# A change to a kernel

A Trainium2 kernel in Tile. Each change is traced through the code before it is run; then its result is given, and at the end why.

## The reference

~~~python
import jax, jax.numpy as jnp
from jax import lax
import numpy as np
D_MODEL = 1024
BATCH = 1
SEQ = 1024
DEPTH = 1
D_MIX = D_MODEL
D_A = D_MIX // 2
D_B = D_MIX - D_A
HEAD_DIM = 64
N_GROUPS_A = D_A // HEAD_DIM
N_GROUPS_B = D_B // HEAD_DIM
K_SHORT = 3
K_CONFORMER = 31
K_FFN = 3
D_FF = 2816
D_IN = 3 * D_A + 2 * D_B
RMS_EPS = 1e-6
LN_EPS = 1e-5
kernel_name = "hybrid_shortconv_conformer_convffn_block"
def rmsnorm(x, g):
    xf = x.astype(jnp.float32)
    y = xf * lax.rsqrt(jnp.mean(xf * xf, axis=-1, keepdims=True) + RMS_EPS)
    return (y * g.astype(jnp.float32)).astype(x.dtype)
def layernorm(x, g, b):
    xf = x.astype(jnp.float32)
    mu = jnp.mean(xf, axis=-1, keepdims=True)
    var = jnp.mean(jnp.square(xf - mu), axis=-1, keepdims=True)
    y = (xf - mu) * lax.rsqrt(var + LN_EPS)
    return (y * g.astype(jnp.float32) + b.astype(jnp.float32)).astype(x.dtype)
def dwconv(x, w):
    k, c = w.shape
    rhs = w[:, None, :].astype(x.dtype)
    return lax.conv_general_dilated(
        x, rhs, window_strides=(1,), padding=[(k // 2, k // 2)],
        dimension_numbers=("NWC", "WIO", "NWC"), feature_group_count=c)
def setup_inputs(seed: int = 0) -> dict:
    key = jax.random.key(seed)
    ks = jax.random.split(key, 16)
    f32 = jnp.float32
    def nrm(k, shape, scale):
        return jax.random.normal(k, shape, f32) * scale
    return {
        "x": jax.random.normal(ks[0], (BATCH, SEQ, D_MODEL), f32),
        "norm_mix_g": 1.0 + nrm(ks[1], (DEPTH, D_MODEL), 0.05),
        "w_in": nrm(ks[2], (DEPTH, D_MODEL, D_IN), D_MODEL ** -0.5),
        "conv_a_w": nrm(ks[3], (DEPTH, K_SHORT, D_A), K_SHORT ** -0.5),
        "conv_b_w": nrm(ks[4], (DEPTH, K_CONFORMER, D_B), K_CONFORMER ** -0.5),
        "conv_b_b": nrm(ks[5], (DEPTH, D_B), 0.02),
        "ln_b_g": 1.0 + nrm(ks[6], (DEPTH, D_B), 0.05),
        "ln_b_b": nrm(ks[7], (DEPTH, D_B), 0.02),
        "w_out": nrm(ks[8], (DEPTH, D_MIX, D_MODEL), D_MIX ** -0.5),
        "norm_ffn_g": 1.0 + nrm(ks[9], (DEPTH, D_MODEL), 0.05),
        "w_gate": nrm(ks[10], (DEPTH, D_MODEL, D_FF), D_MODEL ** -0.5),
        "w_up": nrm(ks[11], (DEPTH, D_MODEL, D_FF), D_MODEL ** -0.5),
        "conv_ffn_w": nrm(ks[12], (DEPTH, K_FFN, D_FF), K_FFN ** -0.5),
        "w_down": nrm(ks[13], (DEPTH, D_FF, D_MODEL), D_FF ** -0.5),
        "norm_final_g": 1.0 + nrm(ks[14], (D_MODEL,), 0.05),
    }
def reference(x, norm_mix_g, w_in, conv_a_w, conv_b_w, conv_b_b, ln_b_g, ln_b_b,
              w_out, norm_ffn_g, w_gate, w_up, conv_ffn_w, w_down, norm_final_g):
    for l in range(DEPTH):
        h = rmsnorm(x, norm_mix_g[l])
        z = jnp.einsum("bsd,de->bse", h, w_in[l])
        a_h, a_bg, a_cg, b_val, b_gate = jnp.split(
            z, [D_A, 2 * D_A, 3 * D_A, 3 * D_A + D_B], axis=-1)
        y_a = a_bg * dwconv(a_cg * a_h, conv_a_w[l])
        u = b_val * jax.nn.sigmoid(b_gate)
        u = dwconv(u, conv_b_w[l]) + conv_b_b[l].astype(u.dtype)
        y_b = jax.nn.silu(layernorm(u, ln_b_g[l], ln_b_b[l]))
        y = jnp.concatenate([y_a, y_b], axis=-1)
        x = x + jnp.einsum("bse,ed->bsd", y, w_out[l])
        h = rmsnorm(x, norm_ffn_g[l])
        g = dwconv(jnp.einsum("bsd,df->bsf", h, w_gate[l]), conv_ffn_w[l])
        v = jnp.einsum("bsd,df->bsf", h, w_up[l])
        x = x + jnp.einsum("bsf,fd->bsd", jax.nn.silu(g) * v, w_down[l])
    return rmsnorm(x, norm_final_g)
_drawn_inputs = setup_inputs
def setup_inputs(seed=0):
    import zlib
    import numpy as np
    out = dict(_drawn_inputs(seed))
    spreads = {}
    factors = {'conv_b_b': 4.19, 'ln_b_b': 7.642}
    for name, (base, spread) in spreads.items():
        noise = np.random.default_rng([zlib.crc32(name.encode()), seed]).standard_normal(out[name].shape)
        drawn = base * np.exp(spread * noise) if base else spread * noise
        out[name] = __import__('jax').numpy.asarray(drawn.astype(out[name].dtype))
    for name, factor in factors.items():
        out[name] = (out[name] * factor).astype(out[name].dtype)
    return out
~~~

## The kernel

This version passes the check below.

~~~python
from contextlib import ExitStack
import concourse.bass as bass
import concourse.tile as tile
from concourse import mybir
from concourse._compat import with_exitstack
F32 = mybir.dt.float32
F32R = mybir.dt.float32r
AF = mybir.ActivationFunctionType
ALU = mybir.AluOpType
PSUM = bass.MemoryType.PSUM
P = 128
S = 1024
H = 512
D = 1024
KD = D // P
D_A = 512
NJ = D_A // P
NCT = 2560 // P
NF = 2816 // P
KC = 31
RMS_EPS = 1e-6
LN_EPS = 1e-5
CHUNKS = [3] * 6 + [4]
STARTS = [sum(CHUNKS[:i]) for i in range(len(CHUNKS))]
UPAD = 16
UW = S + 2 * UPAD
G_MIX, G_FFN, G_FIN = 0, 8, 16
W_A = 24
W_B = W_A + 3 * NJ
B_B = W_B + KC * NJ
LN_G = B_B + NJ
LN_B = LN_G + NJ
W_F = LN_B + NJ
NCONST = W_F + 3 * NF
@with_exitstack
def block_kernel(ctx: ExitStack, tc, xT, win, wout, wgate, wup, wdown, consts, outT):
    nc = tc.nc
    cpool = ctx.enter_context(tc.tile_pool(name="const", bufs=1))
    apool = ctx.enter_context(tc.tile_pool(name="arena", bufs=1))
    wraw = ctx.enter_context(tc.tile_pool(name="wraw", bufs=2))
    wspl = ctx.enter_context(tc.tile_pool(name="wspl", bufs=3))
    tmp = ctx.enter_context(tc.tile_pool(name="tmp", bufs=5))
    accp = ctx.enter_context(tc.tile_pool(name="accp", bufs=1))
    ps = ctx.enter_context(tc.tile_pool(name="ps", bufs=3, space=PSUM))
    psm = ctx.enter_context(tc.tile_pool(name="psm", bufs=2, space=PSUM))
    cst = cpool.tile([P, NCONST], F32, name="cst")
    ones = cpool.tile([P, P], F32, name="ones")
    eps_r = cpool.tile([P, 1], F32, name="eps_r")
    eps_l = cpool.tile([P, 1], F32, name="eps_l")
    R = [apool.tile([P, 8, H], F32R, name=f"r{i}") for i in range(6)]
    u = apool.tile([P, NJ * UW], F32, name="u")
    c = apool.tile([P, NJ * S], F32, name="c")
    rr = apool.tile([P, 2 * S], F32, name="rr")
    xa = apool.tile([P, 3 * S], F32, name="xa")
    h1 = [(R[0], R[1]), (R[2], R[3])]
    yA = [R[4], R[5]]
    yB = [R[0], R[1]]
    h2 = [(R[2], R[3]), (R[0], R[4])]
    ring = []
    for b in (R[5], R[1]):
        v = b.rearrange("p a t -> p (a t)").rearrange("p (s z t) -> p s z t", s=2, z=2)
        ring += [v[:, s] for s in range(2)]
    xs = [c.rearrange("p (k t) -> p k t", t=H), u[:, : 8 * H].rearrange("p (k t) -> p k t", t=H)]
    xr = [xa[:, i * S : i * S + S] for i in range(3)]
    xr += [rr[:, i * S : i * S + S] for i in range(2)]
    xr += [u[:, i * UW : i * UW + S] for i in range(3)]
    r1, rsq = rr[:, :S], rr[:, S:]
    r2 = c[:, :S]
    def f32(ap):
        return ap.bitcast(F32)
    def col(i):
        return cst[:, i : i + 1]
    def half(ap, h):
        return ap[:, h * H : h * H + H]
    def scratch(name):
        return tmp.tile([P, S], F32, tag="t", name=name)
    def psum():
        return ps.tile([P, S], F32, tag="mm", name="mm")
    def urgent():
        return tc.high_priority(offset=3000)
    order = []
    for j in range(NJ):
        order += [("in", 16 + j), ("in", 12 + j)]
    for j in range(NJ):
        order += [("in", j), ("in", 8 + j), ("in", 4 + j)]
    N_IN = len(order)
    order += [("out", 0, dp) for dp in range(4)]
    order += 2 * [("out", 1, dp) for dp in range(4)]
    N_OUT = len(order)
    ffn_idx, down_idx = {}, {}
    def add_ff(f):
        ffn_idx[f] = (len(order), len(order) + 1)
        order.extend([("g", f), ("u", f)])
    add_ff(0)
    for ci, n in enumerate(CHUNKS):
        last = ci == len(CHUNKS) - 1
        for f in range(STARTS[ci] + 1, STARTS[ci] + n):
            add_ff(f)
        if not last:
            add_ff(STARTS[ci + 1])
        for rep in range(2 if last else 1):
            for dp in range(4):
                down_idx[(ci, rep, dp)] = len(order)
                order.append(("d", STARTS[ci], n, dp))
    def w_src(key):
        if key[0] == "in":
            return win[key[1]]
        if key[0] == "out":
            return wout[key[1], key[2]]
        if key[0] == "d":
            return wdown[key[3], :, key[1] : key[1] + key[2]]
        return (wgate if key[0] == "g" else wup)[key[1]]
    prepped = {}
    def prep(idx):
        key = order[idx]
        down = key[0] == "d"
        n = key[2] * 256 if down else D
        raw = wraw.tile([P, D], F32, tag="raw", name=f"raw{idx}")
        hi = wspl.tile([P, D], F32R, tag="whi", name=f"whi{idx}")
        lo = wspl.tile([P, D], F32R, tag="wlo", name=f"wlo{idx}")
        eng = nc.gpsimd if 2 <= idx < N_OUT else nc.vector
        src = w_src(key)
        dst = raw[:, :n]
        if down:
            nc.sync.dma_start(dst.rearrange("p (f c) -> p f c", c=256), src)
        else:
            nc.sync.dma_start(dst, src)
        nc.scalar.activation(hi[:, :n], dst, AF.Copy)
        eng.tensor_tensor(out=lo[:, :n], in0=dst, in1=f32(hi[:, :n]), op=ALU.subtract)
        pat = "p (f c m) -> p f c m" if down else "p (k m) -> p k m"
        kw = dict(c=2, m=P) if down else dict(m=P)
        prepped[idx] = tuple(t[:, :n].rearrange(pat, **kw) for t in (hi, lo))
    nprep = [0]
    def get(idx, ahead=2):
        while nprep[0] <= min(idx + ahead, len(order) - 1):
            prep(nprep[0])
            nprep[0] += 1
        return prepped[idx]
    def mm3(out, whi, wlo, hi, lo, first, last):
        nc.tensor.matmul(out, whi, hi, start=first, stop=False)
        nc.tensor.matmul(out, whi, lo, start=False, stop=False)
        nc.tensor.matmul(out, wlo, hi, start=False, stop=last)
    def mm_half(pt, w, acts, h):
        for k in range(KD):
            mm3(half(pt, h), w[0][:, k, :], w[1][:, k, :], *acts(h, k), k == 0, k == KD - 1)
    def mm_both(outs, ws, acts):
        n = len(ws)
        for k, (wh, wl) in enumerate(ws):
            a = [acts(h, k) for h in range(2)]
            for w, z, s0, s1 in ((wh, 0, k == 0, False), (wh, 1, False, False), (wl, 0, False, k == n - 1)):
                for h in range(2):
                    nc.tensor.matmul(outs[h], w, a[h][z], start=s0, stop=s1)
    def mm_tile(idx, acts):
        whi, wlo = get(idx)
        pt = psum()
        mm_both([half(pt, 0), half(pt, 1)], [(whi[:, k, :], wlo[:, k, :]) for k in range(KD)], acts)
        return pt
    def mean_rstd(parts, out, eps, n):
        m = psm.tile([P, H], F32, tag="sm", name="mean")
        for i, a in enumerate(parts):
            nc.tensor.matmul(m, ones, a, start=i == 0, stop=i == len(parts) - 1)
        st = scratch("std")
        nc.scalar.activation(st[:, :H], m, AF.Sqrt, bias=eps, scale=1.0 / n)
        nc.vector.reciprocal(out, st[:, :H])
    def a1(h, k):
        return h1[h][0][:, k, :], h1[h][1][:, k, :]
    def a2(h, k):
        return h2[h][0][:, k, :], h2[h][1][:, k, :]
    nc.vector.memset(eps_r, RMS_EPS)
    nc.vector.memset(eps_l, LN_EPS)
    nc.vector.memset(ones, 1.0)
    warm = cpool.tile([P, 1], F32, name="warm")
    nc.scalar.activation(warm, eps_r, AF.Sqrt)
    nc.sync.dma_start(xs[0][:, 0, :], xT[0, :, 0])
    nc.gpsimd.dma_start(cst, consts)
    def load_h1(h, k):
        hi, lo = h1[h]
        x = xs[h][:, k, :]
        nc.scalar.activation(hi[:, k, :], x, AF.Copy, scale=col(G_MIX + k))
        nc.vector.scalar_tensor_tensor(lo[:, k, :], x, col(G_MIX + k), f32(hi[:, k, :]), ALU.mult, ALU.subtract)
    acc1 = [None, None]
    def sq_h1(h, k):
        x = xs[h][:, k, :]
        if k == 0:
            acc1[h] = scratch(f"acc{h}")
            nc.gpsimd.tensor_tensor(out=acc1[h][:, :H], in0=x, in1=x, op=ALU.mult)
        else:
            sq = scratch("sq")
            nc.scalar.activation(sq[:, :H], x, AF.Square)
            nc.gpsimd.tensor_tensor(out=acc1[h][:, :H], in0=acc1[h][:, :H], in1=sq[:, :H], op=ALU.add)
    def stat_h1(h):
        r = half(r1, h)
        mean_rstd([acc1[h][:, :H]], r, eps_r, D)
        nc.gpsimd.tensor_tensor(out=half(rsq, h), in0=r, in1=r, op=ALU.mult)
    w0 = get(0, 0)
    nc.sync.dma_start(xs[0][:, 1, :], xT[0, :, 1])
    for q in range(1, 4):
        nc.sync.dma_start(xs[0][:, 2 * q : 2 * q + 2, :], xT[0, :, 2 * q : 2 * q + 2])
    for k in range(KD):
        load_h1(0, k)
    w1 = get(1, 0)
    for q in range(2):
        nc.sync.dma_start(xs[1][:, 4 * q : 4 * q + 4, :], xT[1, :, 4 * q : 4 * q + 4])
    pg, pv = psum(), psum()
    mm_half(pg, w0, a1, 0)
    mm_half(pv, w1, a1, 0)
    for k in range(KD):
        sq_h1(0, k)
    for k in range(KD):
        load_h1(1, k)
    stat_h1(0)
    for k in range(KD):
        sq_h1(1, k)
    mm_half(pg, w0, a1, 1)
    mm_half(pv, w1, a1, 1)
    stat_h1(1)
    def uj(j, a, n):
        return u[:, j * UW + a : j * UW + a + n]
    def b_tile(j, pg, pv):
        g = scratch(f"g{j}")
        with urgent():
            nc.vector.tensor_tensor(out=g, in0=pg, in1=r1, op=ALU.mult)
            nc.scalar.activation(g, g, AF.Sigmoid)
            nc.gpsimd.tensor_tensor(out=g, in0=g, in1=r1, op=ALU.mult)
            nc.gpsimd.memset(uj(j, 0, UPAD), 0.0)
            nc.gpsimd.memset(uj(j, UPAD + S, UPAD), 0.0)
            nc.vector.tensor_tensor(out=uj(j, UPAD, S), in0=pv, in1=g, op=ALU.mult)
    def conv_b(j, h):
        acc = psm.tile([P, H], F32, tag="sm", name="cv")
        fin = half(c[:, j * S : j * S + S], h)
        for k in range(KC):
            src = uj(j, UPAD + h * H + k - KC // 2, H)
            w = col(W_B + j * KC + k)
            if k == 0:
                nc.vector.tensor_scalar(acc, src, w, col(B_B + j), op0=ALU.mult, op1=ALU.add)
            else:
                nc.vector.scalar_tensor_tensor(fin if k == KC - 1 else acc, src, w, acc, ALU.mult, ALU.add)
            yield
    def run(*gens):
        gens = list(gens)
        while gens:
            for g in list(gens):
                if next(g, 0) == 0:
                    gens.remove(g)
    def late():
        return tc.high_priority(offset=-LATE)
    LATE = 1200
    for j in range(NJ):
        if j:
            pg = mm_tile(2 * j, a1)
            pv = mm_tile(2 * j + 1, a1)
        b_tile(j, pg, pv)
        if j < NJ - 1:
            with late():
                run(conv_b(j, 0), conv_b(j, 1))
    with late():
        run(conv_b(3, 0))
    def split(y, hi, lo, lo_eng):
        nc.scalar.activation(hi, y, AF.Copy)
        lo_eng.tensor_tensor(out=lo, in0=y, in1=f32(hi), op=ALU.subtract)
    for j in range(NJ):
        base = 2 * NJ + 3 * j
        ph = mm_tile(base, a1)
        m = scratch(f"m{j}")
        y = scratch(f"y{j}")
        with urgent():
            nc.scalar.activation(m, ph, AF.Copy)
        pc = mm_tile(base + 1, a1)
        with urgent():
            nc.vector.tensor_tensor(out=m, in0=pc, in1=m, op=ALU.mult)
            nc.gpsimd.tensor_tensor(out=m, in0=m, in1=rsq, op=ALU.mult)
            nc.scalar.activation(y, m, AF.Copy, scale=col(W_A + 3 * j + 1))
            nc.vector.scalar_tensor_tensor(y[:, 1:], m[:, : S - 1], col(W_A + 3 * j), y[:, 1:], ALU.mult, ALU.add)
            nc.vector.scalar_tensor_tensor(y[:, : S - 1], m[:, 1:], col(W_A + 3 * j + 2), y[:, : S - 1], ALU.mult, ALU.add)
            nc.gpsimd.tensor_tensor(out=y, in0=y, in1=r1, op=ALU.mult)
        pb = mm_tile(base + 2, a1)
        with urgent():
            nc.vector.tensor_tensor(out=y, in0=pb, in1=y, op=ALU.mult)
            for h in range(2):
                split(half(y, h), yA[h][:, j, :], yA[h][:, NJ + j, :], nc.gpsimd)
    def layernorm(h):
        cc = [half(c[:, j * S : j * S + S], h) for j in range(NJ)]
        s = scratch("ln_s")
        nc.vector.tensor_tensor(out=s[:, :H], in0=cc[0], in1=cc[1], op=ALU.add)
        nc.vector.tensor_tensor(out=s[:, :H], in0=s[:, :H], in1=cc[2], op=ALU.add)
        nc.vector.tensor_tensor(out=s[:, :H], in0=s[:, :H], in1=cc[3], op=ALU.add)
        m = psm.tile([P, H], F32, tag="sm", name="mu")
        nc.tensor.matmul(m, ones, s[:, :H], start=True, stop=True)
        q = scratch("ln_q")
        for j in range(NJ):
            nc.vector.scalar_tensor_tensor(cc[j], m, -1.0 / D_A, cc[j], ALU.mult, ALU.add)
            if j < 2:
                nc.scalar.activation(half(q, j), cc[j], AF.Square)
            else:
                nc.scalar.activation(s[:, :H] if j == 2 else s[:, H:], cc[j], AF.Square)
        nc.vector.tensor_tensor(out=q, in0=q, in1=s, op=ALU.add)
        nc.vector.tensor_tensor(out=half(q, 0), in0=half(q, 0), in1=half(q, 1), op=ALU.add)
        mean_rstd([half(q, 0)], half(q, 1), eps_l, D_A)
        for j in range(NJ):
            nc.vector.tensor_tensor(out=cc[j], in0=cc[j], in1=half(q, 1), op=ALU.mult)
            nc.scalar.activation(cc[j], cc[j], AF.Silu, scale=col(LN_G + j), bias=col(LN_B + j))
            split(cc[j], yB[h][:, j, :], yB[h][:, NJ + j, :], nc.gpsimd)
    def ya(h, k):
        return yA[h][:, k, :], yA[h][:, NJ + k, :]
    def yb(h, k):
        return yB[h][:, k, :], yB[h][:, NJ + k, :]
    for dp in range(4):
        whi, wlo = (t.rearrange("p (e k) m -> p e k m", e=2) for t in get(N_IN + dp))
        for e in range(2):
            dt = 2 * dp + e
            for h in range(2):
                nc.sync.dma_start(half(xr[dt], h), xT[h, :, dt])
            pt = psum()
            mm_both([half(pt, 0), half(pt, 1)], [(whi[:, e, k, :], wlo[:, e, k, :]) for k in range(NJ)], ya)
            with urgent():
                nc.vector.tensor_tensor(out=xr[dt], in0=pt, in1=xr[dt], op=ALU.add)
    layernorm(0)
    with late():
        run(conv_b(3, 1))
    layernorm(1)
    for h in range(2):
        acc = accp.tile([P, H], F32, tag="acc", name=f"acc2{h}")
        for dp in range(4):
            whi, wlo = (t.rearrange("p (e k) m -> p e k m", e=2) for t in get(N_IN + 4 + 4 * h + dp))
            pt = psum()
            for e in range(2):
                dt = 2 * dp + e
                for k in range(NJ):
                    mm3(half(pt, e), whi[:, e, k, :], wlo[:, e, k, :], *yb(h, k), k == 0, k == NJ - 1)
                x = half(xr[dt], h)
                hi, lo = h2[h][0][:, dt, :], h2[h][1][:, dt, :]
                nc.vector.tensor_tensor(out=x, in0=half(pt, e), in1=x, op=ALU.add)
                nc.scalar.activation(hi, x, AF.Copy, scale=col(G_FFN + dt))
                nc.vector.scalar_tensor_tensor(lo, x, col(G_FFN + dt), f32(hi), ALU.mult, ALU.subtract)
                if dt == 0:
                    nc.scalar.activation(acc, x, AF.Square)
                else:
                    sq = scratch("sq")
                    nc.scalar.activation(sq[:, :H], x, AF.Square)
                    if dt < 7:
                        nc.gpsimd.tensor_tensor(out=acc, in0=acc, in1=sq[:, :H], op=ALU.add)
        mean_rstd([acc, sq[:, :H]], half(r2, h), eps_r, D)
    def ff(f):
        pg = mm_tile(ffn_idx[f][0], a2)
        g, cc, v = scratch("g"), scratch("cc"), scratch("v")
        w = W_F + 3 * f
        nc.vector.tensor_tensor(out=g, in0=pg, in1=r2, op=ALU.mult)
        nc.scalar.activation(cc, g, AF.Copy, scale=col(w + 1))
        nc.vector.scalar_tensor_tensor(cc[:, 1:], g[:, : S - 1], col(w), cc[:, 1:], ALU.mult, ALU.add)
        nc.vector.scalar_tensor_tensor(cc[:, : S - 1], g[:, 1:], col(w + 2), cc[:, : S - 1], ALU.mult, ALU.add)
        nc.scalar.activation(cc, cc, AF.Silu)
        pu = mm_tile(ffn_idx[f][1], a2)
        nc.vector.tensor_tensor(out=v, in0=pu, in1=r2, op=ALU.mult)
        nc.vector.tensor_tensor(out=cc, in0=v, in1=cc, op=ALU.mult)
        sl = ring[f % 4]
        split(cc, sl[:, 0, :], sl[:, 1, :], nc.vector)
    def down(ci):
        n, f0 = CHUNKS[ci], STARTS[ci]
        for dp in range(4):
            whi, wlo = get(down_idx[(ci, 0, dp)])
            for e in range(2):
                x = xr[2 * dp + e]
                pt = psum()
                ws = [(whi[:, i, e, :], wlo[:, i, e, :]) for i in range(n)]
                mm_both([half(pt, 0), half(pt, 1)], ws, lambda h, k: [half(ring[(f0 + k) % 4][:, z, :], h) for z in range(2)])
                nc.vector.tensor_tensor(out=x, in0=pt, in1=x, op=ALU.add)
    def down_last(ci, h):
        n, f0 = CHUNKS[ci], STARTS[ci]
        acc = accp.tile([P, H], F32, tag="acc", name=f"acc3{h}")
        pts, ws = {}, {}
        def mms(dt, fs):
            for i in fs:
                sl = ring[(f0 + i) % 4]
                whi, wlo = ws[dt // 2]
                mm3(half(pts[dt // 2], dt % 2), whi[:, i, dt % 2, :], wlo[:, i, dt % 2, :], half(sl[:, 0, :], h), half(sl[:, 1, :], h), i == 0, i == n - 1)
        def finish(dt):
            x = half(xr[dt], h)
            nc.vector.tensor_tensor(out=x, in0=half(pts[dt // 2], dt % 2), in1=x, op=ALU.add)
            if dt == 0:
                nc.scalar.activation(acc, x, AF.Square)
            else:
                sq = scratch("sq")
                nc.scalar.activation(sq[:, :H], x, AF.Square)
                if dt == 7:
                    return sq
                nc.vector.tensor_tensor(out=acc, in0=acc, in1=sq[:, :H], op=ALU.add)
        for dp in range(4):
            if dp < 3:
                ws[dp] = get(down_idx[(ci, h, dp)], 2 if h else 2 - dp)
                pts[dp] = psum()
                for e in range(2):
                    mms(2 * dp + e, range(n - 1) if h == 0 else range(n))
                    if h:
                        finish(2 * dp + e)
        if h == 0:
            for dt in range(6):
                mms(dt, [n - 1])
                finish(dt)
        ws[3] = get(down_idx[(ci, h, 3)])
        pts[3] = psum()
        for e in range(2):
            mms(6 + e, range(n))
            sq = finish(6 + e)
        r = half(r2, h)
        mean_rstd([acc, sq[:, :H]], r, eps_r, D)
        for dt in range(KD):
            o = scratch("o")
            nc.vector.scalar_tensor_tensor(o[:, :H], half(xr[dt], h), col(G_FIN + dt), r, ALU.mult, ALU.mult)
            (nc.sync if dt % 2 else nc.scalar).dma_start(outT[dt, :, h * H : h * H + H], o[:, :H])
    ff(0)
    for ci, n in enumerate(CHUNKS):
        for f in range(STARTS[ci] + 1, STARTS[ci] + n):
            ff(f)
        if ci + 1 < len(CHUNKS):
            ff(STARTS[ci + 1])
            down(ci)
        else:
            down_last(ci, 0)
            down_last(ci, 1)
def kernel(**inputs):
    import numpy as np
    import concourse.bacc as bacc
    from concourse.bass_utils import run_bass_kernel_spmd
    a = {k: np.asarray(v) for k, v in inputs.items()}
    def cols(w, n):
        return w.reshape(KD, P, n, P).transpose(2, 1, 0, 3).reshape(n, P, D)
    def per(v, n):
        return v.reshape(n, P).T
    def taps(w, n):
        return w.reshape(-1, n, P).transpose(2, 1, 0).reshape(P, -1)
    arrays = {
        "xT": a["x"][0].T.reshape(KD, P, 2, H).transpose(2, 1, 0, 3),
        "win": cols(a["w_in"][0], NCT),
        "wout": a["w_out"][0].reshape(2, NJ, P, 4, 2, P).transpose(0, 3, 2, 4, 1, 5).reshape(2, 4, P, D),
        "wgate": cols(a["w_gate"][0], NF),
        "wup": cols(a["w_up"][0], NF),
        "wdown": a["w_down"][0].reshape(NF, P, 4, 256).transpose(2, 1, 0, 3),
        "consts": np.concatenate(
            [
                per(a["norm_mix_g"][0], KD),
                per(a["norm_ffn_g"][0], KD),
                per(a["norm_final_g"], KD),
                taps(a["conv_a_w"][0], NJ),
                taps(a["conv_b_w"][0], NJ),
                per(a["conv_b_b"][0], NJ),
                per(a["ln_b_g"][0], NJ),
                per(a["ln_b_b"][0], NJ),
                taps(a["conv_ffn_w"][0], NF),
            ],
            axis=1,
        ),
    }
    arrays = {k: np.ascontiguousarray(v) for k, v in arrays.items()}
    nc = bacc.Bacc("TRN2", target_bir_lowering=False, num_devices=1)
    args = [nc.dram_tensor(k, v.shape, F32, kind="ExternalInput").ap() for k, v in arrays.items()]
    out = nc.dram_tensor("outT", (KD, P, S), F32, kind="ExternalOutput").ap()
    with tile.TileContext(nc) as tc:
        block_kernel(tc, *args, out)
    r = run_bass_kernel_spmd(nc, [arrays], core_ids=[0])
    y = r.results[0]["outT"].reshape(D, S).T
    return np.ascontiguousarray(y)[None]
~~~

## The check

Each version is built for the chip and then run in the instruction-level simulator with its race detector on. The run must end, and the outputs must be finite and agree with the reference within bounds. A version can fail by a data race, a semaphore race, a deadlock, NaN or inf, wrong values, a read of memory that it has not written, or a refusal by the build. The simulator fills memory that was never written with NaN and refuses most reads of bytes that still belong to an earlier tile. Tile gives a tile its slot at its first write; tiles of one tag take their slots in the order in which the code first writes them, while other ready work may be reordered; a deadlock over slots is found when the kernel is built. The race detector takes semaphore waits and drains, with what follows from them, as order. Queue order serves between TensorE's matmuls and transposes, except in the row-tile case below; on another engine it does not order a compute instruction's write after an earlier compute instruction's read, whatever the distance. It also counts as data races, when nothing orders them, two engines on one PSUM bank and 32-partition quadrant, reads included; two matmuls from different row tiles of one tiling mode into one bank and quadrant; and two Pool instructions in which different Q7 cores both read or both write the same 16 partitions, the cores being counted from each operand's start partition. A wait on an engine's compute instruction covers its earlier compute instructions. Most reads of SBUF or PSUM bytes last written under another tensor's name are refused, padding included.

## Change 1, to the kernel above

~~~diff
--- before.py
+++ after.py
@@ -23,6 +23,7 @@
 CHUNKS = [3] * 6 + [4]
 STARTS = [sum(CHUNKS[:i]) for i in range(len(CHUNKS))]
 UPAD = 16
+WB, TB = 4, 5
 UW = S + 2 * UPAD
 G_MIX, G_FFN, G_FIN = 0, 8, 16
 W_A = 24
@@ -38,20 +39,21 @@
     cpool = ctx.enter_context(tc.tile_pool(name="const", bufs=1))
     apool = ctx.enter_context(tc.tile_pool(name="arena", bufs=1))
     wraw = ctx.enter_context(tc.tile_pool(name="wraw", bufs=2))
-    wspl = ctx.enter_context(tc.tile_pool(name="wspl", bufs=3))
-    tmp = ctx.enter_context(tc.tile_pool(name="tmp", bufs=5))
+    wspl = ctx.enter_context(tc.tile_pool(name="wspl", bufs=WB))
+    tmp = ctx.enter_context(tc.tile_pool(name="tmp", bufs=TB))
     accp = ctx.enter_context(tc.tile_pool(name="accp", bufs=1))
+    stp = ctx.enter_context(tc.tile_pool(name="stp", bufs=1))
     ps = ctx.enter_context(tc.tile_pool(name="ps", bufs=3, space=PSUM))
     psm = ctx.enter_context(tc.tile_pool(name="psm", bufs=2, space=PSUM))
     cst = cpool.tile([P, NCONST], F32, name="cst")
     ones = cpool.tile([P, P], F32, name="ones")
+    ones_r = cpool.tile([P, P], F32R, name="ones_r")
     eps_r = cpool.tile([P, 1], F32, name="eps_r")
     eps_l = cpool.tile([P, 1], F32, name="eps_l")
     R = [apool.tile([P, 8, H], F32R, name=f"r{i}") for i in range(6)]
     u = apool.tile([P, NJ * UW], F32, name="u")
     c = apool.tile([P, NJ * S], F32, name="c")
     rr = apool.tile([P, 2 * S], F32, name="rr")
-    xa = apool.tile([P, 3 * S], F32, name="xa")
     h1 = [(R[0], R[1]), (R[2], R[3])]
     yA = [R[4], R[5]]
     yB = [R[0], R[1]]
@@ -61,13 +63,17 @@
         v = b.rearrange("p a t -> p (a t)").rearrange("p (s z t) -> p s z t", s=2, z=2)
         ring += [v[:, s] for s in range(2)]
     xs = [c.rearrange("p (k t) -> p k t", t=H), u[:, : 8 * H].rearrange("p (k t) -> p k t", t=H)]
-    xr = [xa[:, i * S : i * S + S] for i in range(3)]
-    xr += [rr[:, i * S : i * S + S] for i in range(2)]
-    xr += [u[:, i * UW : i * UW + S] for i in range(3)]
+    ub = [u[:, i * UW : i * UW + S] for i in range(NJ)]
+    cb = [c[:, i * S : i * S + S] for i in range(NJ)]
+    xr = ub[:2] + cb + ub[2:]
     r1, rsq = rr[:, :S], rr[:, S:]
-    r2 = c[:, :S]
+    r2 = r1
     def f32(ap):
         return ap.bitcast(F32)
+    def pool(out, a, b, op):
+        nc.gpsimd.tensor_tensor(out=out, in0=a, in1=b, op=op)
+    def minus(eng, out, a, b):
+        eng.tensor_tensor(out=out, in0=a, in1=b, op=ALU.subtract)
     def col(i):
         return cst[:, i : i + 1]
     def half(ap, h):
@@ -84,8 +90,7 @@
     for j in range(NJ):
         order += [("in", j), ("in", 8 + j), ("in", 4 + j)]
     N_IN = len(order)
-    order += [("out", 0, dp) for dp in range(4)]
-    order += 2 * [("out", 1, dp) for dp in range(4)]
+    order += 2 * [("out", dt) for dt in range(KD)]
     N_OUT = len(order)
     ffn_idx, down_idx = {}, {}
     def add_ff(f):
@@ -106,12 +111,12 @@
         if key[0] == "in":
             return win[key[1]]
         if key[0] == "out":
-            return wout[key[1], key[2]]
+            return wout[key[1]]
         if key[0] == "d":
             return wdown[key[3], :, key[1] : key[1] + key[2]]
         return (wgate if key[0] == "g" else wup)[key[1]]
     prepped = {}
-    def prep(idx):
+    def prep(idx, pieces=None, queue=None):
         key = order[idx]
         down = key[0] == "d"
         n = key[2] * 256 if down else D
@@ -120,16 +125,21 @@
         lo = wspl.tile([P, D], F32R, tag="wlo", name=f"wlo{idx}")
         eng = nc.gpsimd if 2 <= idx < N_OUT else nc.vector
         src = w_src(key)
-        dst = raw[:, :n]
-        if down:
-            nc.sync.dma_start(dst.rearrange("p (f c) -> p f c", c=256), src)
-        else:
-            nc.sync.dma_start(dst, src)
-        nc.scalar.activation(hi[:, :n], dst, AF.Copy)
-        eng.tensor_tensor(out=lo[:, :n], in0=dst, in1=f32(hi[:, :n]), op=ALU.subtract)
         pat = "p (f c m) -> p f c m" if down else "p (k m) -> p k m"
         kw = dict(c=2, m=P) if down else dict(m=P)
         prepped[idx] = tuple(t[:, :n].rearrange(pat, **kw) for t in (hi, lo))
+        def load(a, b):
+            if down:
+                nc.sync.dma_start(raw[:, :n].rearrange("p (f c) -> p f c", c=256), src)
+            else:
+                (queue or nc.sync).dma_start(raw[:, a:b], src[:, a:b])
+        def split_w(a, b):
+            nc.scalar.activation(hi[:, a:b], raw[:, a:b], AF.Copy)
+            minus(eng, lo[:, a:b], raw[:, a:b], f32(hi[:, a:b]))
+        if pieces is None:
+            load(0, n)
+            split_w(0, n)
+        return load, split_w
     nprep = [0]
     def get(idx, ahead=2):
         while nprep[0] <= min(idx + ahead, len(order) - 1):
@@ -155,13 +165,18 @@
         pt = psum()
         mm_both([half(pt, 0), half(pt, 1)], [(whi[:, k, :], wlo[:, k, :]) for k in range(KD)], acts)
         return pt
-    def mean_rstd(parts, out, eps, n):
-        m = psm.tile([P, H], F32, tag="sm", name="mean")
-        for i, a in enumerate(parts):
-            nc.tensor.matmul(m, ones, a, start=i == 0, stop=i == len(parts) - 1)
-        st = scratch("std")
-        nc.scalar.activation(st[:, :H], m, AF.Sqrt, bias=eps, scale=1.0 / n)
-        nc.vector.reciprocal(out, st[:, :H])
+    def total(a, eng):
+        m = psm.tile([P, H], F32, tag="sm", name="total")
+        st = stp.tile([P, S], F32R, tag="st", name="st")
+        hi, lo = st[:, :H], st[:, H:]
+        nc.scalar.activation(hi, a, AF.Copy)
+        minus(eng, lo, a, f32(hi))
+        nc.tensor.matmul(m, ones_r, hi, start=True, stop=False)
+        nc.tensor.matmul(m, ones_r, lo, start=False, stop=True)
+        return m
+    def rstd(m, std, out, eps, n):
+        nc.scalar.activation(std, m, AF.Sqrt, bias=eps, scale=1.0 / n)
+        nc.vector.reciprocal(out, std)
     def a1(h, k):
         return h1[h][0][:, k, :], h1[h][1][:, k, :]
     def a2(h, k):
@@ -169,70 +184,79 @@
     nc.vector.memset(eps_r, RMS_EPS)
     nc.vector.memset(eps_l, LN_EPS)
     nc.vector.memset(ones, 1.0)
+    nc.vector.memset(ones_r.bitcast(F32), 1.0)
     warm = cpool.tile([P, 1], F32, name="warm")
     nc.scalar.activation(warm, eps_r, AF.Sqrt)
-    nc.sync.dma_start(xs[0][:, 0, :], xT[0, :, 0])
-    nc.gpsimd.dma_start(cst, consts)
+    nc.scalar.dma_start(cst, consts)
     def load_h1(h, k):
         hi, lo = h1[h]
         x = xs[h][:, k, :]
         nc.scalar.activation(hi[:, k, :], x, AF.Copy, scale=col(G_MIX + k))
         nc.vector.scalar_tensor_tensor(lo[:, k, :], x, col(G_MIX + k), f32(hi[:, k, :]), ALU.mult, ALU.subtract)
-    acc1 = [None, None]
+    acc1 = [accp.tile([P, H], F32, tag=f"acc{h}", name=f"acc1{h}") for h in range(2)]
     def sq_h1(h, k):
         x = xs[h][:, k, :]
         if k == 0:
-            acc1[h] = scratch(f"acc{h}")
-            nc.gpsimd.tensor_tensor(out=acc1[h][:, :H], in0=x, in1=x, op=ALU.mult)
+            nc.scalar.activation(acc1[h], x, AF.Square)
         else:
             sq = scratch("sq")
             nc.scalar.activation(sq[:, :H], x, AF.Square)
-            nc.gpsimd.tensor_tensor(out=acc1[h][:, :H], in0=acc1[h][:, :H], in1=sq[:, :H], op=ALU.add)
+            eng = nc.gpsimd if h else nc.vector
+            eng.tensor_tensor(out=acc1[h], in0=acc1[h], in1=sq[:, :H], op=ALU.add)
     def stat_h1(h):
         r = half(r1, h)
-        mean_rstd([acc1[h][:, :H]], r, eps_r, D)
-        nc.gpsimd.tensor_tensor(out=half(rsq, h), in0=r, in1=r, op=ALU.mult)
-    w0 = get(0, 0)
-    nc.sync.dma_start(xs[0][:, 1, :], xT[0, :, 1])
-    for q in range(1, 4):
-        nc.sync.dma_start(xs[0][:, 2 * q : 2 * q + 2, :], xT[0, :, 2 * q : 2 * q + 2])
-    for k in range(KD):
-        load_h1(0, k)
-    w1 = get(1, 0)
+        std = scratch("std")[:, :H]
+        rstd(total(acc1[h], nc.vector), std, r, eps_r, D)
+        pool(half(rsq, h), r, r, ALU.mult)
+    first = [prep(i, 2, nc.scalar) for i in range(2)]
+    nprep[0] = 2
+    for a, b in ((0, 2), (2, 8)):
+        for load, _ in first:
+            load(a * P, b * P)
+    for a, b in ((0, 1), (1, 2), (2, 4), (4, 6), (6, 8)):
+        nc.sync.dma_start(xs[0][:, a:b, :], xT[0, :, a:b])
     for q in range(2):
         nc.sync.dma_start(xs[1][:, 4 * q : 4 * q + 4, :], xT[1, :, 4 * q : 4 * q + 4])
+    w01 = [prepped[i] for i in range(2)]
     pg, pv = psum(), psum()
-    mm_half(pg, w0, a1, 0)
-    mm_half(pv, w1, a1, 0)
-    for k in range(KD):
-        sq_h1(0, k)
-    for k in range(KD):
-        load_h1(1, k)
-    stat_h1(0)
-    for k in range(KD):
-        sq_h1(1, k)
-    mm_half(pg, w0, a1, 1)
-    mm_half(pv, w1, a1, 1)
-    stat_h1(1)
+    for h in range(2):
+        for k in range(KD):
+            if h == 0 and k == 0:
+                for _, split_w in first:
+                    split_w(0, 2 * P)
+            if h == 0 and k == 2:
+                for _, split_w in first:
+                    split_w(2 * P, D)
+            load_h1(h, k)
+            for pt, w in zip((pg, pv), w01):
+                mm3(half(pt, h), w[0][:, k, :], w[1][:, k, :], *a1(h, k), k == 0, k == KD - 1)
+            sq_h1(h, k)
+        stat_h1(h)
     def uj(j, a, n):
         return u[:, j * UW + a : j * UW + a + n]
-    def b_tile(j, pg, pv):
-        g = scratch(f"g{j}")
+    def b_tile(j, pg, pv, a, n):
+        g = scratch(f"g{j}")[:, a : a + n]
+        r = r1[:, a : a + n]
         with urgent():
-            nc.vector.tensor_tensor(out=g, in0=pg, in1=r1, op=ALU.mult)
+            nc.vector.tensor_tensor(out=g, in0=pg[:, a : a + n], in1=r, op=ALU.mult)
             nc.scalar.activation(g, g, AF.Sigmoid)
-            nc.gpsimd.tensor_tensor(out=g, in0=g, in1=r1, op=ALU.mult)
-            nc.gpsimd.memset(uj(j, 0, UPAD), 0.0)
-            nc.gpsimd.memset(uj(j, UPAD + S, UPAD), 0.0)
-            nc.vector.tensor_tensor(out=uj(j, UPAD, S), in0=pv, in1=g, op=ALU.mult)
-    def conv_b(j, h):
-        acc = psm.tile([P, H], F32, tag="sm", name="cv")
-        fin = half(c[:, j * S : j * S + S], h)
+            pool(g, g, r, ALU.mult)
+            nc.vector.tensor_tensor(out=uj(j, UPAD + a, n), in0=pv[:, a : a + n], in1=g, op=ALU.mult)
+    for j in range(NJ):
+        nc.gpsimd.memset(uj(j, 0, UPAD), 0.0)
+        nc.gpsimd.memset(uj(j, UPAD + S, UPAD), 0.0)
+    def conv_b(j, h, dve=True):
+        fin = half(cb[j], h)
+        acc = psm.tile([P, H], F32, tag="sm", name="cv") if dve else fin
         for k in range(KC):
             src = uj(j, UPAD + h * H + k - KC // 2, H)
             w = col(W_B + j * KC + k)
             if k == 0:
-                nc.vector.tensor_scalar(acc, src, w, col(B_B + j), op0=ALU.mult, op1=ALU.add)
+                nc.scalar.activation(acc, src, AF.Identity, scale=w, bias=col(B_B + j))
+            elif not dve:
+                t = accp.tile([P, H], F32, tag=f"acc{k % 2}", name="tap")
+                nc.scalar.activation(t, src, AF.Copy, scale=w)
+                pool(acc, acc, t, ALU.add)
             else:
                 nc.vector.scalar_tensor_tensor(fin if k == KC - 1 else acc, src, w, acc, ALU.mult, ALU.add)
             yield
@@ -249,15 +273,23 @@
         if j:
             pg = mm_tile(2 * j, a1)
             pv = mm_tile(2 * j + 1, a1)
-        b_tile(j, pg, pv)
-        if j < NJ - 1:
-            with late():
-                run(conv_b(j, 0), conv_b(j, 1))
-    with late():
-        run(conv_b(3, 0))
+            b_tile(j, pg, pv, 0, S)
+        else:
+            b_tile(0, pg, pv, 0, H)
+            b_tile(0, pg, pv, H, H)
+        with late():
+            if j == 0:
+                run(conv_b(0, 0), conv_b(0, 1))
+            if j == 2:
+                run(conv_b(1, 0), conv_b(2, 0))
+            if j == 3:
+                run(conv_b(3, 0), conv_b(2, 1))
+                run(conv_b(3, 1))
+            if j == 1:
+                run(conv_b(1, 1, False))
     def split(y, hi, lo, lo_eng):
         nc.scalar.activation(hi, y, AF.Copy)
-        lo_eng.tensor_tensor(out=lo, in0=y, in1=f32(hi), op=ALU.subtract)
+        minus(lo_eng, lo, y, f32(hi))
     for j in range(NJ):
         base = 2 * NJ + 3 * j
         ph = mm_tile(base, a1)
@@ -268,80 +300,93 @@
         pc = mm_tile(base + 1, a1)
         with urgent():
             nc.vector.tensor_tensor(out=m, in0=pc, in1=m, op=ALU.mult)
-            nc.gpsimd.tensor_tensor(out=m, in0=m, in1=rsq, op=ALU.mult)
+            pool(m, m, rsq, ALU.mult)
             nc.scalar.activation(y, m, AF.Copy, scale=col(W_A + 3 * j + 1))
             nc.vector.scalar_tensor_tensor(y[:, 1:], m[:, : S - 1], col(W_A + 3 * j), y[:, 1:], ALU.mult, ALU.add)
             nc.vector.scalar_tensor_tensor(y[:, : S - 1], m[:, 1:], col(W_A + 3 * j + 2), y[:, : S - 1], ALU.mult, ALU.add)
-            nc.gpsimd.tensor_tensor(out=y, in0=y, in1=r1, op=ALU.mult)
+            pool(y, y, r1, ALU.mult)
         pb = mm_tile(base + 2, a1)
         with urgent():
             nc.vector.tensor_tensor(out=y, in0=pb, in1=y, op=ALU.mult)
             for h in range(2):
                 split(half(y, h), yA[h][:, j, :], yA[h][:, NJ + j, :], nc.gpsimd)
     def layernorm(h):
-        cc = [half(c[:, j * S : j * S + S], h) for j in range(NJ)]
-        s = scratch("ln_s")
-        nc.vector.tensor_tensor(out=s[:, :H], in0=cc[0], in1=cc[1], op=ALU.add)
-        nc.vector.tensor_tensor(out=s[:, :H], in0=s[:, :H], in1=cc[2], op=ALU.add)
-        nc.vector.tensor_tensor(out=s[:, :H], in0=s[:, :H], in1=cc[3], op=ALU.add)
-        m = psm.tile([P, H], F32, tag="sm", name="mu")
-        nc.tensor.matmul(m, ones, s[:, :H], start=True, stop=True)
-        q = scratch("ln_q")
+        cc = [half(cb[j], h) for j in range(NJ)]
+        s, std = half(ub[2 * h], 0), half(ub[2 * h], 1)
+        q, r = half(ub[2 * h + 1], 0), half(ub[2 * h + 1], 1)
+        nc.vector.tensor_tensor(out=s, in0=cc[0], in1=cc[1], op=ALU.add)
+        nc.vector.tensor_tensor(out=s, in0=s, in1=cc[2], op=ALU.add)
+        nc.vector.tensor_tensor(out=s, in0=s, in1=cc[3], op=ALU.add)
+        m = total(s, nc.vector)
         for j in range(NJ):
             nc.vector.scalar_tensor_tensor(cc[j], m, -1.0 / D_A, cc[j], ALU.mult, ALU.add)
-            if j < 2:
-                nc.scalar.activation(half(q, j), cc[j], AF.Square)
+            nc.scalar.activation(q if j == 0 else s, cc[j], AF.Square)
+            if j:
+                nc.vector.tensor_tensor(out=q, in0=q, in1=s, op=ALU.add)
+        rstd(total(q, nc.vector), std, r, eps_l, D_A)
+        for j in range(NJ):
+            nc.vector.tensor_tensor(out=cc[j], in0=cc[j], in1=r, op=ALU.mult)
+            nc.scalar.activation(cc[j], cc[j], AF.Silu, scale=col(LN_G + j), bias=col(LN_B + j))
+            split(cc[j], yB[h][:, j, :], yB[h][:, NJ + j, :], nc.vector)
+    def y_of(h, k):
+        t, j = (yA, k) if k < NJ else (yB, k - NJ)
+        return t[h][:, j, :], t[h][:, NJ + j, :]
+    def out_mm(pt, e, w, h, ks):
+        for k in ks:
+            mm3(half(pt, e), w[0][:, k, :], w[1][:, k, :], *y_of(h, k), k == 0, k == KD - 1)
+    r2_parts = []
+    def out_done(pt, dt, h, acc):
+        x = half(xr[dt], h)
+        hi, lo = h2[h][0][:, dt, :], h2[h][1][:, dt, :]
+        with urgent():
+            nc.vector.tensor_tensor(out=x, in0=half(pt, dt % 2), in1=x, op=ALU.add)
+            nc.scalar.activation(hi, x, AF.Copy, scale=col(G_FFN + dt))
+            nc.vector.scalar_tensor_tensor(lo, x, col(G_FFN + dt), f32(hi), ALU.mult, ALU.subtract)
+        if dt == 0:
+            nc.scalar.activation(acc, x, AF.Square)
+        else:
+            sq = scratch("sq")
+            nc.scalar.activation(sq[:, :H], x, AF.Square)
+            if h == 0:
+                pool(acc, acc, sq[:, :H], ALU.add)
             else:
-                nc.scalar.activation(s[:, :H] if j == 2 else s[:, H:], cc[j], AF.Square)
-        nc.vector.tensor_tensor(out=q, in0=q, in1=s, op=ALU.add)
-        nc.vector.tensor_tensor(out=half(q, 0), in0=half(q, 0), in1=half(q, 1), op=ALU.add)
-        mean_rstd([half(q, 0)], half(q, 1), eps_l, D_A)
-        for j in range(NJ):
-            nc.vector.tensor_tensor(out=cc[j], in0=cc[j], in1=half(q, 1), op=ALU.mult)
-            nc.scalar.activation(cc[j], cc[j], AF.Silu, scale=col(LN_G + j), bias=col(LN_B + j))
-            split(cc[j], yB[h][:, j, :], yB[h][:, NJ + j, :], nc.gpsimd)
-    def ya(h, k):
-        return yA[h][:, k, :], yA[h][:, NJ + k, :]
-    def yb(h, k):
-        return yB[h][:, k, :], yB[h][:, NJ + k, :]
-    for dp in range(4):
-        whi, wlo = (t.rearrange("p (e k) m -> p e k m", e=2) for t in get(N_IN + dp))
-        for e in range(2):
-            dt = 2 * dp + e
+                nc.vector.tensor_tensor(out=acc, in0=acc, in1=sq[:, :H], op=ALU.add)
+    HEAD = 4
+    for h in range(2):
+        acc = accp.tile([P, H], F32, tag=f"acc{h}", name=f"acc2{h}")
+        pts, ws = {}, {}
+        def start(dt):
+            nc.sync.dma_start(half(xr[dt], h), xT[h, :, dt])
+            ws[dt] = get(N_IN + 8 * h + dt, 0 if h == 0 and dt < HEAD else 2)
+            if dt % 2 == 0:
+                pts[dt // 2] = psum()
+        head = HEAD if h == 0 else 0
+        for dt in range(head):
+            start(dt)
+            out_mm(pts[dt // 2], dt % 2, ws[dt], h, range(NJ - 1))
+        if h == 0:
+            with urgent():
+                layernorm(0)
+            layernorm(1)
+        for dt in range(KD):
+            if dt >= head:
+                start(dt)
+            out_mm(pts[dt // 2], dt % 2, ws[dt], h, range(NJ - 1 if dt < head else 0, KD))
+            out_done(pts[dt // 2], dt, h, acc)
+        r2_parts.append(acc)
+    def stat_r2(h):
+        std = scratch("std")[:, :H]
+        rstd(total(r2_parts[h], nc.vector), std, half(r2, h), eps_r, D)
+    def ff(f):
+        if f:
+            pg = mm_tile(ffn_idx[f][0], a2)
+        else:
+            w = get(ffn_idx[0][0])
+            pg = psum()
             for h in range(2):
-                nc.sync.dma_start(half(xr[dt], h), xT[h, :, dt])
-            pt = psum()
-            mm_both([half(pt, 0), half(pt, 1)], [(whi[:, e, k, :], wlo[:, e, k, :]) for k in range(NJ)], ya)
-            with urgent():
-                nc.vector.tensor_tensor(out=xr[dt], in0=pt, in1=xr[dt], op=ALU.add)
-    layernorm(0)
-    with late():
-        run(conv_b(3, 1))
-    layernorm(1)
-    for h in range(2):
-        acc = accp.tile([P, H], F32, tag="acc", name=f"acc2{h}")
-        for dp in range(4):
-            whi, wlo = (t.rearrange("p (e k) m -> p e k m", e=2) for t in get(N_IN + 4 + 4 * h + dp))
-            pt = psum()
-            for e in range(2):
-                dt = 2 * dp + e
-                for k in range(NJ):
-                    mm3(half(pt, e), whi[:, e, k, :], wlo[:, e, k, :], *yb(h, k), k == 0, k == NJ - 1)
-                x = half(xr[dt], h)
-                hi, lo = h2[h][0][:, dt, :], h2[h][1][:, dt, :]
-                nc.vector.tensor_tensor(out=x, in0=half(pt, e), in1=x, op=ALU.add)
-                nc.scalar.activation(hi, x, AF.Copy, scale=col(G_FFN + dt))
-                nc.vector.scalar_tensor_tensor(lo, x, col(G_FFN + dt), f32(hi), ALU.mult, ALU.subtract)
-                if dt == 0:
-                    nc.scalar.activation(acc, x, AF.Square)
-                else:
-                    sq = scratch("sq")
-                    nc.scalar.activation(sq[:, :H], x, AF.Square)
-                    if dt < 7:
-                        nc.gpsimd.tensor_tensor(out=acc, in0=acc, in1=sq[:, :H], op=ALU.add)
-        mean_rstd([acc, sq[:, :H]], half(r2, h), eps_r, D)
-    def ff(f):
-        pg = mm_tile(ffn_idx[f][0], a2)
+                mm_half(pg, w, a2, h)
+            stat_r2(0)
+            stat_r2(1)
         g, cc, v = scratch("g"), scratch("cc"), scratch("v")
         w = W_F + 3 * f
         nc.vector.tensor_tensor(out=g, in0=pg, in1=r2, op=ALU.mult)
@@ -366,7 +411,7 @@
                 nc.vector.tensor_tensor(out=x, in0=pt, in1=x, op=ALU.add)
     def down_last(ci, h):
         n, f0 = CHUNKS[ci], STARTS[ci]
-        acc = accp.tile([P, H], F32, tag="acc", name=f"acc3{h}")
+        acc = accp.tile([P, H], F32, tag=f"acc{h}", name=f"acc3{h}")
         pts, ws = {}, {}
         def mms(dt, fs):
             for i in fs:
@@ -402,11 +447,22 @@
             mms(6 + e, range(n))
             sq = finish(6 + e)
         r = half(r2, h)
-        mean_rstd([acc, sq[:, :H]], r, eps_r, D)
-        for dt in range(KD):
-            o = scratch("o")
-            nc.vector.scalar_tensor_tensor(o[:, :H], half(xr[dt], h), col(G_FIN + dt), r, ALU.mult, ALU.mult)
-            (nc.sync if dt % 2 else nc.scalar).dma_start(outT[dt, :, h * H : h * H + H], o[:, :H])
+        std = scratch("std")[:, :H]
+        if h == 0:
+            nc.vector.tensor_tensor(out=acc, in0=acc, in1=sq[:, :H], op=ALU.add)
+            m = total(acc, nc.vector)
+        else:
+            m = psm.tile([P, H], F32, tag="sm", name="total")
+            nc.tensor.matmul(m, ones, acc, start=True, stop=False)
+            nc.tensor.matmul(m, ones, sq[:, :H], start=False, stop=True)
+        rstd(m, std, r, eps_r, D)
+        with ExitStack() as st:
+            if h == 0:
+                st.enter_context(tc.high_priority(offset=-3000))
+            for dt in range(KD):
+                o = scratch("o")
+                nc.vector.scalar_tensor_tensor(o[:, :H], half(xr[dt], h), col(G_FIN + dt), r, ALU.mult, ALU.mult)
+                (nc.sync if dt % 2 else nc.scalar).dma_start(outT[dt, :, h * H : h * H + H], o[:, :H])
     ff(0)
     for ci, n in enumerate(CHUNKS):
         for f in range(STARTS[ci] + 1, STARTS[ci] + n):
@@ -431,7 +487,7 @@
     arrays = {
         "xT": a["x"][0].T.reshape(KD, P, 2, H).transpose(2, 1, 0, 3),
         "win": cols(a["w_in"][0], NCT),
-        "wout": a["w_out"][0].reshape(2, NJ, P, 4, 2, P).transpose(0, 3, 2, 4, 1, 5).reshape(2, 4, P, D),
+        "wout": cols(a["w_out"][0], KD),
         "wgate": cols(a["w_gate"][0], NF),
         "wup": cols(a["w_up"][0], NF),
         "wdown": a["w_down"][0].reshape(NF, P, 4, 256).transpose(2, 1, 0, 3),
@@ -454,7 +510,7 @@
     nc = bacc.Bacc("TRN2", target_bir_lowering=False, num_devices=1)
     args = [nc.dram_tensor(k, v.shape, F32, kind="ExternalInput").ap() for k, v in arrays.items()]
     out = nc.dram_tensor("outT", (KD, P, S), F32, kind="ExternalOutput").ap()
-    with tile.TileContext(nc) as tc:
+    with tile.TileContext(nc, schedule_with_timeline_sim=True) as tc:
         block_kernel(tc, *args, out)
     r = run_bass_kernel_spmd(nc, [arrays], core_ids=[0])
     y = r.results[0]["outT"].reshape(D, S).T
~~~

### Trace

1. Hunks in order.
 - `WB, TB = 4, 5`: pool "wspl" goes from 3 to 4 buffers, "tmp" stays at 5. A pool "stp" (tag "st", 1 buffer) and a tile `ones_r` are added; `xa` is removed.
 - `xr = ub[:2] + cb + ub[2:]`: the residual moves into `u` and `c`. `r2 = r1`.
 - `order`: output weights become `2 * [("out", dt) for dt in range(KD)]`; `wout` uses `cols`.
 - `prep` may return piecewise `load` and `split_w`.
 - `total` and `rstd` replace `mean_rstd`, with F32R halves in "st".
 - Prologue: consts on the scalar queue, `acc1` in tags "acc0"/"acc1", per-k interleaving of loads and matmuls.
 - `b_tile` works on slices, pads are cleared up front, `conv_b` gains a ScalarE/GpSimd variant with "tap" tiles, and conv calls are reordered.
 - `layernorm` scratch moves to `ub`; the output projection gets a head of 4 tiles.
 - `ff(0)`, `down_last` and the scheduler option are altered.

2. Does SBUF still hold it? Bytes per partition:
 - R 6*16384 = 98304; u 4*1056*4 = 16896; c 16384; rr 8192. Sum 139776.
 - wraw 8192, wspl 2*4*4096 = 32768, tmp 20480, accp 2*2048 = 4096, stp 4096. Sum 209408.
 - NCONST = 24+12+124+12+66 = 238, so cst is 952; ones and ones_r are 1024; three small tiles are padded to at most about 100. About 211490 in all.
 - Usable space is about 208 KiB = 212992, so some 1500 bytes remain. PSUM is 3*2 + 2 = 8 banks.

3. Prologue. `prep(0)` and `prep(1)` take both "raw" slots and two of four slots of each split tag. Columns 0:256 and 256:1024 are both loaded, and `split_w(0, 2 * P)` precedes k=0, `split_w(2 * P, D)` precedes k=2. Matmul k=2 reads columns 256:384, written by then. Each bank of `pg` and `pv` sees start only at k=0 of its half. `ones_r` is filled by `nc.vector.memset(ones_r.bitcast(F32), 1.0)` before `total` reads it. The Trainium skill does not say whether a builder demands a rounded producer there; 1.0 itself loses nothing.

4. Conv. The memsets of the `u` pads come after all reads of `xs[1]`, so Tile orders them. For `conv_b(1, 1, False)`, k=0 writes `fin` by `AF.Identity` with pointer scale and bias; k=1 uses tag "acc1", k=2 "acc0", k=30 "acc0". Their earlier holders, `acc1[h]`, are last read in `stat_h1`. GpSimd touches only SBUF here. "sm" never has more than two open: (0,0),(0,1); (1,0),(2,0); (3,0),(2,1); (3,1). All four `cb` tiles are written in both halves before the output stage.

5. Could the head deadlock over slots? `start(0..3)` calls `get(N_IN + dt, 0)`, so `ws` holds four splits in four slots, and two of three "mm" slots are open. `start(4)` calls `get(N_IN+4, 2)`, needing the slots of weights 0 to 2, whose remaining matmuls for dt=0..3 come earlier in the code. No cycle follows from these lines.

6. What do the head's DMAs overwrite? `start` opens with `nc.sync.dma_start(half(xr[dt], h), xT[h, :, dt])`. With h=0 the targets are:
 - dt=0: xr[0] = ub[0], half 0;
 - dt=1: xr[1] = ub[1], half 0;
 - dt=2: xr[2] = cb[0], half 0;
 - dt=3: xr[3] = cb[1], half 0.
 All four calls stand in the loop `for dt in range(head)`, before `layernorm(0)`.

7. What does `layernorm(0)` read next? `cc = [half(cb[j], h) for j in range(NJ)]`. For j=0 and j=1 these are exactly the bytes that the dt=2 and dt=3 DMAs filled with columns of x. The conv outputs of channels 0 to 255 for the first 512 positions are gone. Could `urgent()` let the layernorm run ahead of the DMA? No: it alters priority only, and Tile keeps the read-after-write dependency in the traced order, so the read sees x.

8. The reverse damage: `s = half(ub[0], 0)` and `q = half(ub[1], 0)` are written by `layernorm(0)`, over the residual tiles just loaded for dt=0 and dt=1. Is there a reload? The later loop has `if dt >= head: start(dt)`, so dt=0..3 are not loaded again. `out_done` then adds the matmul to `half(xr[0], 0)`, which holds the last square of a centred value, and to `half(xr[1], 0)`, which holds the sum of squares (near 512 times the variance). Moreover xr[2] and xr[3] hold `cc[0]` and `cc[1]` after Silu. Positions 0 to 511 lose the residual in four of eight dim tiles, and their mean and variance mix x with conv output.

9. Is the result finite? x, squares, Sqrt of a non-negative sum plus eps, Silu: all finite. The bytes stay in tiles `u` and `c`, always written earlier, so no unwritten or foreign read arises. The dependencies are on real tiles and Tile supplies waits, so no race follows either.

10. Remaining places.
 - h=1: `layernorm(1)` uses ub[2] and ub[3], before `start(6)` and `start(7)`; its `cc` are half 1, loaded only in the h=1 loop. That half is clean.
 - `out_done` writes R[2], R[3] for h=0 (old `h1[1]`, dead), and R[0], R[4] for h=1, after h=0 consumed yB[0] and yA[0].
 - `r2 = r1`: last old use is the `pool(y, y, r1, ALU.mult)` of j=3, ordered before `stat_r2`.
 - In `down_last`, the "o" tiles at low priority take "t" slots in code order and depend on nothing of h=1.

11. Weighing: nothing found stops the build or the run; step 3's F32R memset is a small refusal risk. Steps 6 to 8 hold on every schedule, because the code order itself places the loads before the layernorm that reads and overwrites the same bytes. The forecast is a run that ends with finite outputs wrong far beyond tolerance in the first 512 positions.

Verdict before the run: it gives wrong values (chance of passing: 3 in 100).

### Result

The version gave wrong values.

~~~text
output 0 (1, 1024, 1024): relative error 6.891e-01 (under 2e-2 is asked for); farthest at (0, 275, 138): 11.640125274658203 for -1.807803750038147
~~~

## Trying a fix

Steps 6 to 8 found this fault. The reported element (0, 275, 138) has position 275, in half 0, and dim 138, in `xr[1]`: the `half(ub[1], 0)` of step 8, overwritten as `q` and never reloaded. The relative error 6.891e-01 covers the whole output.

~~~diff
--- before.py
+++ after.py
@@ -357,5 +357,4 @@
         pts, ws = {}, {}
         def start(dt):
-            nc.sync.dma_start(half(xr[dt], h), xT[h, :, dt])
             ws[dt] = get(N_IN + 8 * h + dt, 0 if h == 0 and dt < HEAD else 2)
             if dt % 2 == 0:
@@ -370,4 +369,5 @@
             layernorm(1)
         for dt in range(KD):
+            nc.sync.dma_start(half(xr[dt], h), xT[h, :, dt])
             if dt >= head:
                 start(dt)
~~~

Each residual half is now loaded once, after both layernorms have used `u` and `c` and before `out_done` adds to it. The early matmuls of the head touch neither tile, so they stay. Tile orders the loads behind the layernorm accesses. Space, slots and open accumulation groups do not change. The remaining risk is a second value error that the first hid, or a changed schedule; the code order shows neither. Chance of passing: 92 in 100.

The patched version passed the check.

The run confirms that moving the one `dma_start` line suffices for the simulator's check; the patched version was not run on a chip. The patch cures the fault. It gives up the early placing of the first four residual loads, an overlap that was never safe there. Elsewhere the `start` calls of h = 1 already stood after both layernorms, so the code shows no second place to mend.

## Why change 1 failed

Tile orders dependent accesses as the code writes them, and no priority changes which value a read receives. A residual half may therefore be loaded only after the last use of its storage as layernorm input or scratch. Before the change `xr` lay in `xa`, `rr` and `u`, and `layernorm` worked in `c` and scratch tiles, so no load met it. A chip would compute the same wrong values; not run.

The trace in hindsight. The forecast before change 1 was right. Steps 6 to 8 decided it.

Step 10 says `R[0], R[4] for h=1, after h=0 consumed yB[0] and yA[0]`, which the code order bears out. Its claim that half 1 is clean in `layernorm(1)` also holds: in the failing version the h = 1 loads come after both layernorms.

One detail is false: step 8 puts the sum of squares in `half(xr[1], 0)` near 512 times the variance, but each partition's `q` adds only four squares, one per j, and 512 are reached only when `total(q, nc.vector)` sums over the 128 partitions; the verdict does not rest on it.

The result settles step 3's doubt about the memset through `ones_r.bitcast(F32)`: the version was built and ran. It also settles step 5, since no slot deadlock was reported, and step 2, since the space sufficed. The pass of the patched version shows that the check finds no second fault in the rest of the change.

To carry over. When a change moves a tile onto the storage of another buffer and hoists its load, list every later read and scratch write of that buffer in code order; Tile preserves that order and does not notice that the value is the wrong one.
